# A change to a kernel

A Trainium2 kernel in raw Bass. Each change is traced through the code before it is run; then its result is given, and at the end why.

## The inputs

From the reference program:

~~~python
D_MODEL = 1024
BATCH = 1
SEQ = 256
DEPTH = 2
PLE_DIM = 256
ROPE_THETA = 500000.0
NORM_EPS = 1e-6
Q_BLOCK = 128
DA_HEADS = 4
DA_DQK = 64
DA_DV = 2 * DA_DQK
DA_ROT = DA_DQK // 4
SSD_HEADS = 8
SSD_HEADDIM = 64
SSD_DINNER = SSD_HEADS * SSD_HEADDIM
SSD_GROUPS = 2
SSD_DSTATE = 128
SSD_CONV = 4
SSD_CHUNK = 128
SSD_CONV_DIM = SSD_DINNER + 2 * SSD_GROUPS * SSD_DSTATE
GLA_HEADS = 4
GLA_DK = 64
GLA_DV = 128
GLA_GATE_RANK = 16
GLA_GATE_NORMALIZER = 16.0
GLA_CHUNK = 64
DA_WIDTH = DA_HEADS * DA_DV
GLA_WIDTH = GLA_HEADS * GLA_DV
MIX_WIDTH = DA_WIDTH + SSD_DINNER + GLA_WIDTH
D_FF = -(-8 * D_MODEL // (3 * 256)) * 256
IN_SIZES = (
    DA_HEADS * 2 * DA_DQK,
    DA_HEADS * 2 * DA_DQK,
    DA_WIDTH,
    SSD_DINNER,
    SSD_CONV_DIM,
    SSD_HEADS,
    GLA_HEADS * GLA_DK,
    GLA_HEADS * GLA_DK,
    GLA_WIDTH,
    GLA_WIDTH,
    GLA_GATE_RANK,
)
IN_COLS = sum(IN_SIZES)
IN_SPLITS = tuple(int(v) for v in np.cumsum(IN_SIZES)[:-1])
DEPTH_2 = 4
def setup_inputs(seed=0):
    out = dict(first_inputs(seed))
    for name, value in second_inputs(seed + 1).items():
        if name != "x":
            out[name + "_2"] = value
    return out
def setup_inputs(seed=0):
    import zlib
    import numpy as np
    out = dict(_drawn_inputs(seed))
    spreads = {}
    factors = {'da_q_norm': 5.793,
     'da_k_norm': 5.641,
     'da_lambda_q1': 4.074,
     'da_lambda_k2': 3.647,
     'da_sub_norm': 5.756,
     'ssd_conv_b': 2.928,
     'ssd_norm': 4.26,
     'gla_b_gate': 8.0,
     'gla_norm': 7.303,
     'ffn_norm': 3.312,
     'norm_gain_2': 7.431,
     'moba_qk_gain_2': 8.0,
     'swa_qk_gain_2': 8.0,
     'swa_sinks_2': 200.0}
    for name, (base, spread) in spreads.items():
        noise = np.random.default_rng([zlib.crc32(name.encode()), seed]).standard_normal(out[name].shape)
        drawn = base * np.exp(spread * noise) if base else spread * noise
        out[name] = __import__('jax').numpy.asarray(drawn.astype(out[name].dtype))
    for name, factor in factors.items():
        out[name] = (out[name] * factor).astype(out[name].dtype)
    return out
~~~

## The kernel

This version passes the check below. Parts that the changes do not touch are left out, as marked.

~~~python
import math
from contextlib import ExitStack
import numpy as np
import concourse.bass as bass
from concourse import mybir
F32 = mybir.dt.float32
F32R = mybir.dt.float32r
BF16 = mybir.dt.bfloat16
I32 = mybir.dt.int32
ALU = mybir.AluOpType
ACT = mybir.ActivationFunctionType
AX = mybir.AxisListType.X
P = 128
D = 1024
KT = D // P
S = 256
TT = S // P
FF = 2816
NF = FF // P
# ... lines 20 to 24 left out
OFF_Z, OFF_X, OFF_B, OFF_C, OFF_DT = 1536, 2048, 2560, 2816, 3072
OFF_GQ, OFF_GK, OFF_GV, OFF_GG, OFF_LR = 3080, 3336, 3592, 4104, 4616
# ... lines 27 to 29 left out
def constants():
# ... lines 31 to 60 left out
    at, cols = {}, 0
    for name, a in parts.items():
        at[name] = (cols, cols + a.shape[1])
        cols += a.shape[1]
    return np.concatenate([a.astype(np.float32) for a in parts.values()], 1), at
ATT_STEP = dict(v_copied=1, pv_done=1, y_ready=1, scores=2, qk_ready=1, y_high=1)
NORMED = dict(qk_sq=1, qk_ss=1, qk_rs=1, qk_n=1, qk_rot=1, negmax=2, exps=2)
KINDS = {
    "da": dict(ATT_STEP, **NORMED, p_ready=1, p_tr=1, pt_ready=1, y_sq=1, y_ss=1, y_rs=1, y_whole=1),
    "moba": dict(ATT_STEP, **NORMED, p_ready=2, p_tr=2, pt_ready=2),
    "swa": dict(ATT_STEP, **NORMED, p_ready=2, p_tr=2, pt_ready=2),
    "sb": dict(ATT_STEP, s_read=2, sb_log=2, sb_spm=2, sb_later=2, sb_la=2, sb_exp=2, pt_ready=2),
}
SSD = dict.fromkeys("""ssd_z ssd_conv ssd_act ssd_cum ssd_cumc ssd_xtok ssd_cb ssd_xe ssd_st ssd_m ssd_stc ssd_y ssd_yg
                       ssd_sq ssd_ss ssd_rs ssd_yn ssd_yh ssd_yl""".split(), 2) | dict(ssd_dif=4, ssd_dec=4)
GLA = dict.fromkeys("""gla_u gla_ls gla_scan gla_ked gla_e gla_ev gla_dec gla_kee gla_tr gla_kt gla_att gla_attm gla_states
                       gla_st gla_o gla_oc gla_sq gla_ss gla_rs gla_yn gla_yh gla_yl""".split(), 2)
# ... lines 78 to 83 stand in the diff
N_UNITS = len(MIX_UNITS)
ADA_SLOTS = 4
ADA_BLOCK = ADA_SLOTS * P
ADA_BLOCKS = 6 * D // ADA_BLOCK
SLOT_MIX, SLOT_PLE, SLOT_ADA, SLOT_FF, SLOT_SMALL = 0, 2, 4, 8, 11
N_SLOTS = 15
PART_DOWN = 4
PART_LAST = 2
PART_SECOND = 3
def split_index(what, f):
    if what == "down":
        return 3 * f + (4 if f < NF - 1 else 2) if isinstance(f, int) else 3 * f + 4
    if isinstance(f, int) and f == 0:
# ... lines 97 to 103 stand in the diff
    return (lambda i: i), (lambda i: True)
def query_part(att, i):
    return PART_SECOND if att == "swa" and i % 2 else 0
def schedule():
    phases, at = [], {}
    def phase(kind, counts, **more):
        phases.append((kind, dict(at), more))
        for k, v in counts.items():
            at[k] = at.get(k, 0) + v
    def slots(base, uses):
        return {f"slot{base + n}": u for n, u in enumerate(uses)}
    def split(uses):
        return {f"{k}{n}": u for n, u in enumerate(uses) for k in ("slot", "high", "unit_done")}
    def norm(split="", **more):
        counts = dict(squares=4, sumsq=1, rstd=1)
        if split != "ffn" or more["stack"] == 1:
            counts.update(h_ready=KT)
        if more["gain"][0] == "two":
            counts.update(h_scaled=KT)
        if split:
            counts.update(h_high=KT, h_parts=KT)
        if split == "ffn":
            counts.update(w_high=1, **slots(SLOT_MIX + 1, [1]))
        phase("norm", counts, split=split, **more)
    def first_units(counts):
        for k, v in dict(w_high=3, **slots(SLOT_MIX, [1]), **slots(SLOT_FF, [1, 1])).items():
            counts[k] = counts.get(k, 0) + v
        return counts
    def attention(kind, n, **more):
        counts = {k: v * n for k, v in KINDS[kind].items()}
        counts.update(split([n] * 4))
        if kind != "da":
            first_units(counts)
# ... lines 137 to 143 stand in the diff
        counts = dict(silu_ready=NF, mid=NF, mid_high=NF, mid_ready=NF, up_done=NF, down_done=NF,
                      w_high=3 * NF - 4, **slots(SLOT_FF, [NF - 2, NF - 2, NF]))
        if ada is not None:
            counts.update(ada_sums=ADA_BLOCKS, ada_stored=ADA_BLOCKS, **slots(SLOT_ADA, [ADA_BLOCKS] * ADA_SLOTS))
        start = dict(at)
        phase("ffn", counts, ada=ada, **more)
        return start
    phase("setup", dict(x_ready=4))
    for l in range(DEPTH):
        norm(gain=("attn", l), split="att", att="da", layer=l)
        if l == 0:
            phase("setup_2", {})
# ... lines 156 to 161 stand in the diff
        ada_at = ffn(ada=l, layer=l, stack=1)
        add(gate=None, last=("down_done", 0))
        phase("ada_units", {}, ada=l, start=ada_at)
        phase("ple", dict(ple_t=1, ple_tc=1, ple_s=KT, ple_d=KT, x_ready=4,
                          **slots(SLOT_SMALL + 2, [4] * 2), **slots(SLOT_PLE, [4] * 2)), layer=l, start=ada_at)
        phase("ada_end", {}, ada=l, start=ada_at)
    ada_at = None
    for l in range(DEPTH_2):
        kind = ("sb", "moba", "swa")[l % 3]
        norm(gain=("two", l, 0), split="att", att=kind, layer=l)
        if ada_at:
            phase("ada_units", {}, ada=l + 1, start=ada_at)
        attention(kind, 8, layer=l)
# ... lines 175 to 185 left out
def two_stacks(nc, a, table_dram, cols, out):
    phases = schedule()
    ctx = ExitStack()
    with ctx:
        ctx.enter_context(nc.allow_non_contiguous_dma(reason="small parameters"))
        def sb(name, shape, dt=F32):
            return ctx.enter_context(nc.sbuf_tensor(name, shape, dt))
        xT = sb("xT", [P, KT, S])
        hT = sb("hT", [P, KT, S])
# ... lines 195 to 197 left out
        wslot = sb("wslot", [P, SLOT_SMALL, D])
# ... lines 199 to 223 left out
        h_hi = sb("h_hi", [P, KT, S], F32R)
        h_lo = sb("h_lo", [P, KT, S], F32R)
        cum = sb("cum", [P, 8])
        wend = sb("wend", [P, 4])
        w_hi = sb("w_hi", [P, PART_DOWN + 1, D], F32R)
        w_lo = sb("w_lo", [P, PART_DOWN + 1, D], F32R)
# ... lines 230 to 261 left out
        w_small = wsmall[:, 0:2, :].rearrange("p a c -> p (a c)")[:, 0:48 * KT].rearrange("p (k c) -> p k c", k=KT)
# ... lines 263 to 273 left out
        bank = ctx.enter_context(nc.psum_tensor("bank", [P, 4, 512], F32))
        names = sorted({k for _, at, _ in phases for k in at if not k.startswith(("slot", "extra", "high", "unit_done"))})
        sem = {k: ctx.enter_context(nc.semaphore(k)) for k in names}
        slot_full = [ctx.enter_context(nc.semaphore(f"slot_full{n}")) for n in range(N_SLOTS)]
        slot_used = [ctx.enter_context(nc.semaphore(f"slot_used{n}")) for n in range(N_SLOTS)]
        slot_high = [ctx.enter_context(nc.semaphore(f"slot_high{n}")) for n in range(4)]
        unit_done = [ctx.enter_context(nc.semaphore(f"unit_done{n}")) for n in range(4)]
# ... lines 281 to 283 left out
        consts_ready = ctx.enter_context(nc.semaphore("consts_ready"))
# ... lines 285 to 294 left out
        def C(name, lo=0, hi=None):
            b, e = cols[name]
            return const[:, b + lo:(e if hi is None else b + hi)]
        def B(n, lo=0, hi=512):
            return bank[:, n, lo:hi]
# ... lines 300 to 352 left out
        def _(sp):
            def unit(w, row_tiles, col, width=P):
                return w[0:row_tiles * P, bass.ds(col, width)].rearrange("(k p) c -> p k c", p=P)
            def mix_slot(n):
                return wslot[:, n, :].rearrange("p (k c) -> p k c", k=KT)
            def load(n, dst, src, uses):
                sp.wait_ge(slot_used[n], uses)
                sp.dma_start(dst, src).then_inc(slot_full[n], 16)
            def ada_unit(ada, n, col, need):
                src = a["ada_w_2"][ada][2 * P * n:2 * P * n + 2 * P, bass.ds(col, ADA_BLOCK)]
                load(SLOT_ADA + n, wslot[:, SLOT_ADA + n, :].rearrange("p (j c) -> p j c", j=2),
                     src.rearrange("(j p) c -> p j c", p=P), need)
            def att_weights(kind, l):
                if kind == "da":
                    return a["w_in"][l], a["w_out"][l], (OFF_DA_Q, OFF_DA_K, OFF_DA_V)
                return a[kind + "_w_in_2"][l // 3], a[kind + "_w_out_2"][l // 3], (0, D, D + P if kind == "swa" else 2 * D)
            def kv_load(w, n, kv, need):
                src = unit(w, KT, D + P * (n - 1) + 64 * kv, 64)
# ... lines 371 to 376 stand in the diff
                return [a[n][l] for n in names]
            def first_units(stack, l, used):
                for n, w in enumerate(ffn_weights(stack, l)[0:2]):
                    load(SLOT_FF + n, mix_slot(SLOT_FF + n), unit(w, KT, 0), used[n] + 1)
            def third_unit(stack, l, used):
                load(0, mix_slot(0), unit(ffn_weights(stack, l)[0], KT, P), used + 1)
            for kind, at, ph in phases:
                u = [at.get(f"slot{n}", 0) for n in range(N_SLOTS)]
                if kind == "norm" and ph["split"] == "ffn":
                    _, wu, _ = ffn_weights(ph["stack"], ph["layer"])
                    load(1, mix_slot(1), unit(wu, KT, P), u[1] + 1)
# ... lines 388 to 394 left out
                elif kind == "att":
                    w, wo, offs = att_weights(ph["att"], ph["layer"])
# ... lines 397 to 407 left out
                    else:
                        group, fresh = grouping(ph["att"], n)
                        def pair(i, c):
                            if i < n and ph["att"] != "swa":
                                load(c, mix_slot(c), unit(w, KT, offs[c] + P * i), u[c] + i + 1)
                            elif i < n and c == 0:
                                load(0, mix_slot(0), unit(w, KT, P * i), u[0] + i + 1)
                            elif i < n and fresh(i):
# ... lines 416 to 421 left out
                        for i in range(n - 1):
# ... lines 423 to 425 left out
                            load(3, wslot[:, 3, :], wo[P * i:P * i + P, :], u[3] + i + 1)
                            if i == 0 and ph["att"] != "da":
# ... lines 428 to 454 stand in the diff
                    wg, wu, wd = ffn_weights(ph["stack"], ph["layer"])
                    ada = ph["ada"]
                    g_s, u_s, d_s = SLOT_FF, SLOT_FF + 1, SLOT_FF + 2
                    def two_steps(cols, rows, need, acol, aneed):
                        for b in range(2):
                            if cols[b] is not None:
                                load(g_s, mix_slot(g_s), unit(wg, KT, cols[b]), need[b])
                                load(u_s, mix_slot(u_s), unit(wu, KT, cols[b]), need[2 + b])
                            load(d_s, wslot[:, d_s, :], wd[bass.ds(rows[b], P), :], need[4 + b])
                            if ada is not None:
# ... lines 465 to 469 left out
                    with sp.Fori(1, NF // 2 - 1) as i:
                        cols = [sp.snap((2 * i + b) * P + P) for b in range(2)]
                        rows = [sp.snap((2 * i + b) * P) for b in range(2)]
                        need = [sp.snap(2 * i + (base[n] + n % 2 + n // 4)) for n in range(6)]
# ... lines 474 to 486 left out
                elif kind == "ple":
                    l = ph["layer"]
                    with sp.Fori(0, KT // 2) as i:
                        col = [sp.snap((2 * i + b) * P) for b in range(2)]
                        need = [sp.snap(i + u[SLOT_PLE + b] + 1) for b in range(2)]
# ... lines 492 to 496 left out
            sp.wait_ge(rows_ready, 1)
            sp.dma_start(out[0].rearrange("(t p) d -> p t d", p=P), x_rows[:, :, :]).then_inc(stored, 16)
            sp.wait_ge(stored, 16)
        @block.tensor
        def _(pe):
            for n in range(N_SLOTS):
                pe.sem_inc(slot_used[n], 1)
            def wk(n, k):
                return wslot[:, n, P * k:P * k + P]
            def three(dst, w, cols, hi, lo, start, stop):
                pe.matmul(dst, w_hi[:, w, cols], hi, start=start, stop=False, skip_group_check=True)
                pe.matmul(dst, w_hi[:, w, cols], lo, start=False, stop=False, skip_group_check=True)
                return pe.matmul(dst, w_lo[:, w, cols], hi, start=False, stop=stop, skip_group_check=True)
            def ada_sum(at, block):
                s = SLOT_ADA + ADA_SLOTS - 1
                pe.wait_ge(slot_used[s], at.get(f"slot{s}", 0) + block + 2)
                pe.wait_ge(consts_ready, 1)
# ... lines 514 to 516 left out
            def k_cols(k):
                return slice(P * k, P * k + P)
            def split_tile(n, part, dst, ready, first=None):
                pe.wait_ge(slot_used[n], ready)
# ... lines 521 to 524 left out
                mm.then_inc(unit_done[n], 1)
# ... lines 526 to 540 left out
            pe.wait_ge(consts_ready, 1)
# ... lines 542 to 545 left out
                    mm = pe.transpose(acc[:, m, P * t:P * t + P], x_rows[:, t, P * m:P * m + P], ident)
            mm.then_inc(x_turned, 1)
            pe.wait_ge(loaded, 16 * len(loads))
# ... lines 549 to 554 stand in the diff
                def project(i, first):
                    split_tile(0, 0, B(0, 0, 256), g("slot0") + i + 2, g("h_parts") - KT if first else None)
                    split_tile(1, 1, B(0, 256, 512), g("slot1") + i + 2)
                def scores(i):
                    pe.wait_ge(sem["qk_ready"], g("qk_ready") + i + 1)
                    for hh in range(2):
                        r = slice(64 * hh, 64 * hh + 64)
                        pe.matmul(bank[:, 2 + hh, 0:256], qk[r, 256:384], qk[r, 0:256], start=True, stop=True)
                        pe.matmul(bank[:, 2 + hh, 256:384], qk[r, 384:512], qk[r, 128:256], start=True, stop=True)\
                            .then_inc(sem["scores"], 1)
                def later_sums(i):
                    for hh in range(2):
                        pe.wait_ge(sem["sb_spm"], g("sb_spm") + 2 * i + hh + 1)
                        pe.matmul(bank[:, 2 + hh, 0:256], C("later"), sm[:, hh, 0:256], start=True, stop=False)
# ... lines 569 to 571 left out
                def values(i):
                    pe.wait_ge(sem["v_copied"], g("v_copied") + i + 1)
                    pe.wait_ge(sem["pt_ready"], g("pt_ready") + 2 * i + 2)
                    for hh in range(2):
                        c = slice(64 * hh, 64 * hh + 64)
                        pe.matmul(bank[c, 3, 0:256], v_sb[:, 0, c], pt[:, hh, 0:256], start=True, stop=False)
                        mm = pe.matmul(bank[c, 3, 128:256], v_sb[:, 1, c], pt[:, hh, 256:384], start=False, stop=True)
                    mm.then_inc(sem["pv_done"], 1)
                def project_v(i, t):
                    if t == 0:
                        pe.wait_ge(slot_full[2], 16 * (g("slot2") + g("extra2") + i + 1))
# ... lines 583 to 587 left out
                    if t == 1:
                        mm.then_inc(slot_used[2], 1)
                def out(i, last=False):
                    pe.wait_ge(slot_used[3], g("slot3") + i + 2)
                    pe.wait_ge(sem["y_ready"], g("y_ready") + i + 1)
                    split_out(PART_DOWN, last).then_inc(unit_done[3], 1)
# ... lines 594 to 612 left out
            def ahead(ph, at):
# ... lines 614 to 617 left out
                def project(i, n, lo=0, hi=KT):
                    if lo == 0:
                        pe.wait_ge(slot_used[n], g(f"slot{n}") + (group(i) if n else i) + 2)
                    part = n if n else query_part(att, i)
# ... lines 622 to 625 left out
                    if hi == KT:
                        mm.then_inc(unit_done[n], 1)
                def project_v(i):
                    loads = 32 if att == "swa" else 16
                    pe.wait_ge(slot_full[2], 16 * (g("slot2") + g("extra2")) + loads * (group(i) + 1))
# ... lines 631 to 638 left out
                    mm.then_inc(slot_used[2], 1)
# ... lines 640 to 661 left out
                def turn_weights(i):
                    if i + 1 < n and fresh(i + 1):
                        pe.wait_ge(sem["v_copied"], g("v_copied") + group(i + 1) + 1)
                    for hh in range(heads):
                        pe.wait_ge(sem["p_ready"], g("p_ready") + heads * i + hh + 1)
                        for b in range(3):
                            mm = pe.transpose(bank[:, 2 + hh, P * b:P * b + P], pr[:, hh, P * b:P * b + P], ident)
                        mm.then_inc(sem["p_tr"], 1)
                def values(i):
                    width = P // heads
                    v = P * (group(i) % 2)
                    pe.wait_ge(sem["v_copied"], g("v_copied") + group(i) + 1)
                    pe.wait_ge(sem["pt_ready"], g("pt_ready") + heads * i + heads)
                    pe.wait_ge(sem["qk_ready"], g("qk_ready") + min(i + 2, n))
                    for hh in range(heads):
                        c, d = slice(width * hh, width * hh + width), slice(v + width * hh, v + width * hh + width)
                        pe.matmul(bank[c, 1, 0:256], v_sb[:, 0, d], pt[:, hh, 0:256], start=True, stop=False)
                        mm = pe.matmul(bank[c, 1, 128:256], v_sb[:, 1, d], pt[:, hh, 256:384], start=False, stop=True)
                    mm.then_inc(sem["pv_done"], 1)
                def out_sums(i):
                    pe.wait_ge(sem["y_sq"], g("y_sq") + i + 1)
                    pe.matmul(B(1, 256, 512), C("ones"), ysq[:, 0:256], start=True, stop=True).then_inc(sem["y_ss"], 1)
                def out(i, last=False):
# ... lines 685 to 690 stand in the diff
                project_v(0)
                turn(0)
                project(1, 0)
# ... lines 694 to 699 stand in the diff
                        norm_sums(i + 1)
                    if i:
                        out(i - 1)
                    if more and fresh(i + 1):
                        project_v(i + 1)
                    if more:
                        turn(i + 1)
                    if much and fresh(i + 2):
                        project(i + 2, 0)
                        turn_weights(i)
                        project(i + 2, 1, 0, 3)
                        values(i)
                        project(i + 2, 1, 3, 6)
                        if att == "da":
                            out_sums(i)
                        project(i + 2, 1, 6)
                    elif much:
                        project(i + 2, 0, 0, 6)
                        turn_weights(i)
                        project(i + 2, 0, 6)
                        values(i)
# ... lines 721 to 740 stand in the diff
                    for t in range(TT):
                        dst = B(b, 256 * t, 256 * t + 256)
                        for k in range(KT):
                            hi, lo = h_hi[:, k, P * t:P * t + P], h_lo[:, k, P * t:P * t + P]
                            w, rest = w_hi[:, part:part + 2, k_cols(k)], w_lo[:, part:part + 2, k_cols(k)]
                            pe.matmul(dst, hi, w, start=(k == 0), stop=False, skip_group_check=True)
                            pe.matmul(dst, lo, w, start=False, stop=False, skip_group_check=True)
                            mm = pe.matmul(dst, hi, rest, start=False, stop=(k == KT - 1), skip_group_check=True)
                    mm.then_inc(sem["mix_done"], 2)
                def out(u, j, y, last=False):
                    part = split_unit(u)
                    c = slice(256 * j, 256 * j + 256)
                    for m in range(KT):
                        mm = three(acc[:, m, :], part, k_cols(m), y[0][:, c], y[1][:, c], False, False)
                        tile_added(mm, m, last)
# ... lines 756 to 766 stand in the diff
                    for t in range(TT):
                        mm = pe.transpose(B(2, 8 * t, 8 * t + 8), dt_sb[:, P * t:P * t + P], const[32:40, c:c + 8])
# ... lines 769 to 772 left out
                def ssd_sums(gr):
# ... lines 774 to 778 left out
                    da = dts[:, 7, 8 * gr:8 * gr + 8]
                    pe.matmul(B(3, 16, 24), C("upto"), da, start=True, stop=True)
# ... lines 781 to 844 left out
                def gla_values(gr):
# ... lines 846 to 848 left out
                    for hh in range(2):
                        d = slice(64 * hh, 64 * hh + 64)
                        for t in range(TT):
                            pe.matmul(bank[:, hh, 256 + P * t:384 + P * t], v_sb[:, t, P * hh:P * hh + P], attm[:, hh, P * t:P * t + P],
                                      start=True, stop=False)
                            for c in ((1,) if t == 0 else (2, 3)):
                                mm = pe.matmul(bank[:, hh, 256 + 64 * c:320 + 64 * c], st[d, P * (c - 1):P * c],
                                               qk[d, 64 * c:64 * c + 64], start=False, stop=(c != 2))
                    mm.then_inc(sem["gla_o"], 1)
# ... lines 858 to 867 stand in the diff
                tile(4, 2, 0)
                tile(5, 2, 1)
# ... lines 870 to 921 left out
            for kind, at, ph in phases:
# ... lines 923 to 935 left out
                elif kind == "ffn":
# ... lines 937 to 940 left out
                    def up(f, b):
                        for n in range(2):
                            s = SLOT_FF + n
                            pe.wait_ge(slot_used[s], g(f"slot{s}") + f)
# ... lines 945 to 947 left out
                    def first_two():
                        for s in (SLOT_FF, SLOT_FF + 1, 0):
                            pe.wait_ge(slot_used[s], g(f"slot{s}") + 1)
# ... lines 951 to 957 left out
                        pe.wait_ge(slot_used[1], g("slot1") + 1)
# ... lines 959 to 961 left out
                    def down(f, b, part=PART_DOWN, last=False):
                        s = SLOT_FF + 2
                        pe.wait_ge(slot_used[s], g(f"slot{s}") + f + 2)
# ... lines 965 to 993 left out
                elif kind == "ple":
# ... lines 995 to 1002 left out
                    def ple_tile(i, b, reused):
# ... lines 1004 to 1006 left out
                        pe.wait_ge(slot_full[s], 16 * (g(f"slot{s}") + i + 1))
# ... lines 1008 to 1010 left out
                        mm.then_inc(slot_used[s], 1)
                        s = SLOT_SMALL + 2 + b
                        pe.wait_ge(slot_full[s], 16 * (g(f"slot{s}") + i + 1))
# ... lines 1014 to 1016 left out
                        mm.then_inc(slot_used[s], 1)
                    ple_tile(0, 0, False)
                    pe.wait_ge(sem["ada_stored"], ph["start"].get("ada_stored", 0) + ADA_BLOCKS - 1)
# ... lines 1020 to 1030 left out
        def _(act):
# ... lines 1032 to 1035 left out
            def copy(dst, src):
                return act.activation(dst, src, ACT.Copy)
# ... lines 1038 to 1052 left out
            def mix_high(n, part, loads):
                act.wait_ge(slot_full[n], loads)
                copy(w_hi[:, part, :], wslot[:, n, :]).then_inc(slot_high[n], 1)
            def unit_loads(at, att, n, i):
                return 16 * (at.get(f"slot{n}", 0) + at.get(f"extra{n}", 0)) + (32 if att == "swa" and n == 1 else 16) * (i + 1)
# ... lines 1058 to 1063 stand in the diff
                def whole(i, prior, more):
                    if i is not None:
                        act.wait_ge(unit_done[1], g("unit_done1") + i + 1)
                        copy(qk[:, :], B(0)).then_inc(sem["qk_ready"], 1)
                    if prior is not None:
# ... lines 1069 to 1072 left out
                        copy(y_hi[:, 0:256], B(3, 0, 256)).then_inc(sem["y_high"], 1)
                    if i is None:
                        return
                    act.wait_ge(slot_used[2], g("slot2") + i + 2)
                    copy(v_sb[:, :, 0:P], B(1, 256, 512).rearrange("p (t d) -> p t d", t=TT)).then_inc(sem["v_copied"], 1)
# ... lines 1078 to 1086 left out
                    if prior is not None:
                        act.wait_ge(unit_done[3], g("unit_done3") + i)
# ... lines 1089 to 1096 left out
            def ahead(ph, at):
# ... lines 1098 to 1101 left out
                def square(i):
                    last, width = (1, 512) if fresh(i) else (0, 256)
                    act.wait_ge(unit_done[last], g(f"unit_done{last}") + (group(i) if fresh(i) else i) + 1)
# ... lines 1105 to 1109 left out
                def v_copy(i):
                    v = P * (group(i) % 2)
                    act.wait_ge(slot_used[2], g("slot2") + group(i) + 2)
                    copy(v_sb[:, :, v:v + P], bank[:, 2:4, 384:512]).then_inc(sem["v_copied"], 1)
# ... lines 1114 to 1131 left out
                def y_high(i):
                    act.wait_ge(sem["y_whole"], g("y_whole") + i + 1)
                    copy(y_hi[:, 0:256], y_sb[:, 0:256]).then_inc(sem["y_high"], 1)
                ff_high = lambda c: high(SLOT_FF + c, c, 16 * (g(f"slot{SLOT_FF + c}") + 1))
                def next_high(i):
                    if i < n:
                        qk_high(i)
# ... lines 1139 to 1144 stand in the diff
                    act.wait_ge(sem["pv_done"], g("pv_done") + i + 1)
                    if att == "da":
# ... lines 1147 to 1152 stand in the diff
                v_copy(0)
                square(1)
                if att == "swa":
                    qk_high(2)
                for i in range(n):
                    more, much = i + 1 < n, i + 2 < n
                    if i and att == "da":
                        y_root(i - 1)
                        y_high(i - 1)
                    if more:
# ... lines 1163 to 1166 left out
                    if i:
                        act.wait_ge(unit_done[3], g("unit_done3") + i)
# ... lines 1169 to 1173 left out
                    for hh in range(heads):
                        act.wait_ge(sem["p_tr"], g("p_tr") + heads * i + hh + 1)
                        copy(pt[:, hh, :], bank[:, 2 + hh, 0:384]).then_inc(sem["pt_ready"], 1)
# ... lines 1177 to 1181 left out
                if att == "da":
                    y_root(n - 1)
                    y_high(n - 1)
                else:
                    high(0, 2, unit_loads(at, att, 0, n))
# ... lines 1187 to 1200 stand in the diff
                def gate_exps(gr):
                    after("gla_scan", gr + 1)
# ... lines 1203 to 1206 left out
                def ssd_silu(gr):
                    act.preload_act_table(ACT.Silu)
                    after("mix_done", 6 * gr + 6)
# ... lines 1210 to 1226 left out
                def y_high(name, gr, y):
                    after(name + "_yn", gr + 1)
                    copy(y[0], y_sb[:, :]).then_inc(sem[name + "_yh"], 1)
                def gla_v(gr):
                    after("mix_done", 16 + 8 * gr)
                    copy(v_sb[:, :, :], B(1).rearrange("p (t d) -> p t d", t=TT))
                def gla_silu(gr):
                    act.preload_act_table(ACT.Silu)
                    after("mix_done", 20 + 8 * gr)
# ... lines 1236 to 1238 left out
                    after("gla_oc", gr + 1)
                    act.activation(ysq[:, :], y_sb[:, :], ACT.Square).then_inc(sem["gla_sq"], 1)
# ... lines 1241 to 1248 stand in the diff
                unit_high(2)
                unit_high(3)
# ... lines 1251 to 1256 left out
                unit_high(4)
                gate_log(0)
                unit_high(5)
                gate_exps(0)
                for u in (6, 7, 8):
                    unit_high(u)
# ... lines 1263 to 1313 left out
            for kind, at, ph in phases:
# ... lines 1315 to 1353 left out
                elif kind == "ffn":
                    act.preload_act_table(ACT.Silu)
                    def step(f, b, more=True, first=False):
# ... lines 1357 to 1366 left out
                        copy(mid_hi[:, b, :], mid[:, b, :]).then_inc(sem["mid_high"], 1)
# ... lines 1368 to 1374 left out
                elif kind == "ple":
# ... lines 1376 to 1378 left out
                    copy(qk[:, :], B(2)).then_inc(sem["ple_tc"], 1)
                    act.preload_act_table(ACT.Sigmoid)
                    with act.Fori(0, KT // 2) as i:
                        for b in range(2):
                            s = SLOT_PLE + b
                            act.wait_ge(slot_used[s], g(f"slot{s}") + i + 2)
# ... lines 1385 to 1387 left out
        def _(dve):
# ... lines 1389 to 1393 left out
            dve.memset(attm[:, :, :], 0.0).then_inc(consts_ready, 1)
# ... lines 1395 to 1398 left out
            for n, r in enumerate((P, N_B, 96, 96)):
# ... lines 1400 to 1402 left out
            def low_of(n, part, count):
                dve.wait_ge(slot_high[n], count)
                dve.tensor_tensor(w_lo[:, part, :], wslot[:, n, :], w_hi[:, part, :], ALU.subtract)\
                   .then_inc(slot_used[n], 1)
# ... lines 1407 to 1412 stand in the diff
                mix_low = lambda m, part, i: low_of(m, part, g(f"high{m}") + i + 1)
                def end_weights(i):
                    for hh in range(2):
                        dve.wait_ge(sem["sb_later"], g("sb_later") + 2 * i + hh + 1)
                        dve.tensor_tensor(pr[:, hh, :], lb[:, hh, :], bank[:, 2 + hh, 0:384], ALU.subtract)\
# ... lines 1418 to 1421 left out
                def out_low(i):
                    dve.wait_ge(sem["y_high"], g("y_high") + i + 1)
                    dve.tensor_tensor(y_lo[:, 0:256], B(3, 0, 256), y_hi[:, 0:256], ALU.subtract).then_inc(sem["y_ready"], 1)
                def whole(i, prior, more):
                    if prior is not None:
# ... lines 1427 to 1457 left out
            def ahead(ph, at):
# ... lines 1459 to 1527 left out
                def y_low(i):
                    dve.wait_ge(sem["y_high"], g("y_high") + i + 1)
                    dve.tensor_tensor(y_lo[:, 0:256], y_sb[:, 0:256] if att == "da" else B(1, 0, 256), y_hi[:, 0:256],
                                      ALU.subtract).then_inc(sem["y_ready"], 1)
                ff_low = lambda c: low(SLOT_FF + c, c, g("w_high") + c + 1)
                def next_low(i):
                    if i < n:
                        qk_low(i)
# ... lines 1536 to 1543 stand in the diff
                if att == "swa":
                    qk_low(2)
                for i in range(n):
                    more = i + 1 < n
                    if i and att == "da":
# ... lines 1549 to 1551 left out
                    if more:
# ... lines 1553 to 1556 left out
                    if more:
# ... lines 1558 to 1568 left out
            def ada_unit(at, ada, i, n, waits):
                s = SLOT_ADA + n
                for j in range(2):
                    k = 2 * n + j
                    dve.drain()
                    if j == 0:
                        dve.wait_ge(slot_full[s], 16 * (at.get(f"slot{s}", 0) + i + 1))
                    w, c = wslot[:, s, ADA_BLOCK * j:ADA_BLOCK * j + ADA_BLOCK], c_act[:, k:k + 1]
# ... lines 1577 to 1582 left out
                last.then_inc(slot_used[s], 1)
            def ada_store(at, ada, block):
                dve.wait_ge(sem["ada_sums"], at.get("ada_sums", 0) + block + 1)
                c = ADA_SLOTS * block
                dve.tensor_tensor(mod[:, ada, bass.ds(c, ADA_SLOTS)], B(3, 0, ADA_SLOTS),
                                  ada_bias[:, ada // 2, bass.ds(48 * (ada % 2) + c, ADA_SLOTS)], ALU.add)\
                   .then_inc(sem["ada_stored"], 1)
# ... lines 1590 to 1600 stand in the diff
                    per_group = lambda ap: ap.rearrange("p (g h) -> p g h", g=2).unsqueeze(2).broadcast_to([P, 2, TT, 4])
                    after("mix_dt", 1)
# ... lines 1603 to 1622 left out
                    dve.tensor_tensor(both(da), both(dt), per_group(a_neg[:, l, :]), ALU.mult).then_inc(sem["ssd_da"], 1)
                def gate(gr):
# ... lines 1625 to 1633 left out
                    dve.tensor_tensor(chunks(rs2[:, 256:512]), chunks(bc)[:, :, 63:64].broadcast_to([P, 4, 64]), chunks(bc),
                                      ALU.subtract).then_inc(sem["gla_ked"], 1)
# ... lines 1636 to 1704 left out
                def y_low(name, gr, y):
                    after(name + "_yh", gr + 1)
                    dve.tensor_tensor(y[1], y_sb[:, :], y[0], ALU.subtract).then_inc(sem[name + "_yl"], 1)
# ... lines 1708 to 1730 left out
                def gla_copied(gr):
                    after("gla_o", gr + 1)
                    dve.tensor_copy(two(y_sb[:, :]), bank[:, 0:2, 256:512]).then_inc(sem["gla_oc"], 1)
                def gla_normed(gr):
                    after("gla_rs", gr + 1)
# ... lines 1736 to 1743 stand in the diff
                unit_low(4)
                gate(0)
                unit_low(5)
                convolve(0, 1)
                unit_low(6)
                unit_low(7)
                differences(0)
                ssd_tokens(0)
                unit_low(8)
                ssd_state(0)
                ssd_weights(0)
                unit_low(9)
                ssd_gated(0)
                unit_low(10)
# ... lines 1758 to 1802 left out
            for kind, at, ph in phases:
                g = lambda k: at.get(k, 0)
                if kind == "norm":
# ... lines 1806 to 1828 left out
                    if shifted and ph["split"] == "att":
                        for k in range(KT):
                            dve.tensor_scalar(hT[:, k, :], sqT[:, k, :], shift(k), None, ALU.add).then_inc(sem["h_ready"], 1)
# ... lines 1832 to 1871 left out
                elif kind == "add":
                    name, freed = ph["last"]
                    done = slot_used[int(name[4:])] if name[:4] == "slot" else \
                        unit_done[int(name[9:])] if name[:4] == "unit" else sem[name]
                    for q in range(4):
# ... lines 1877 to 1883 left out
                        else:
                            l, part = ph["gate"]
# ... lines 1886 to 1889 left out
                elif kind == "ffn":
                    ada = ph["ada"]
                    def step(f, b, i, more=True, waits=True, first=False):
# ... lines 1893 to 1900 left out
                        dve.tensor_tensor(mid_lo[:, b, :], mid[:, b, :], mid_hi[:, b, :], ALU.subtract).then_inc(sem["mid_ready"], 1)
# ... lines 1902 to 1923 left out
                elif kind == "ple":
                    with dve.Fori(0, KT // 2) as i:
                        for b in range(2):
                            s = SLOT_SMALL + 2 + b
                            dve.wait_ge(slot_used[s], g(f"slot{s}") + i + 2)
# ... lines 1929 to 1962 left out
~~~

## The check

Each version is built for the chip and then run in the instruction-level simulator with its race detector on. The run must end, and the outputs must be finite and agree with the reference within bounds. A version can fail by a data race, a semaphore race, a deadlock, NaN or inf, wrong values, a read of memory that it has not written, or a refusal by the build. The simulator fills memory that was never written with NaN and refuses most reads of bytes that still belong to an earlier tile.

## Change 1, to the kernel above

~~~diff
--- before.py
+++ after.py
@@ -78,6 +78,7 @@
 MIX = SSD | GLA | dict(mix_small=1, mix_turned=1, mix_dt=1, mix_pgk=1, ssd_u=1, ssd_ln=1, ssd_da=1)
 MIX_SLOTS = 8
 MIX_PARTS = 5
+MIX_FIRST = (3, 0, 1, 4, 2)
 MIX_UNITS = tuple(("ssd", 0, n) for n in range(6)) + tuple(("ssd", 1, n) for n in range(6)) + \
     (("out", 0, 0), ("out", 0, 1)) + tuple(("gla", 0, n) for n in range(6)) + (("out", 1, 0), ("out", 1, 1)) + \
     tuple(("gla", 1, n) for n in range(6)) + (("out", 2, 0), ("out", 2, 1), ("out", 3, 0), ("out", 3, 1))
@@ -97,7 +98,9 @@
         return 0 if what == "gate" else 1
     return 3 * f - (1 if what == "gate" else 0)
 def mix_part(u):
-    return (u + 3) % MIX_PARTS
+    return MIX_FIRST[u] if u < MIX_PARTS else (u + 3) % MIX_PARTS
+def mix_prior(u):
+    return max([v for v in range(u) if mix_part(v) == mix_part(u)], default=None)
 def grouping(att, n):
     if att == "swa":
         return (lambda i: i // (n // 2)), (lambda i: i % (n // 2) == 0)
@@ -137,7 +140,7 @@
         if kind == "swa":
             counts.update(extra1=2, extra2=2, slot1=2, high1=2, unit_done1=2, slot2=2, v_copied=2)
         counts.update(high2=0, unit_done2=0)
-        phase("att", counts, att=kind, n=n, **more)
+        phase("att", counts, att=kind, n=n, next={}, **more)
     def add(**more):
         phase("add", dict(x_ready=4, tiles_done=3), **more)
     def ffn(ada=None, **more):
@@ -156,6 +159,7 @@
         attention("da", 4, layer=l)
         counts = dict(MIX, mix_high=N_UNITS, mix_done=N_UNITS, **slots(SLOT_MIX, [N_UNITS // MIX_SLOTS] * MIX_SLOTS))
         counts.update({f"slot{SLOT_SMALL}": 1, f"extra{SLOT_SMALL}": 1})
+        phases[-1][2]["next"] = dict(at)
         phase("mix", first_units(counts), layer=l)
         add(gate=None, last=("mix_done", 0))
         norm(gain=("ffn", l), split="ffn", layer=l, stack=1)
@@ -371,6 +375,28 @@
                 sp.wait_ge(slot_used[n], need)
                 for half in range(2):
                     sp.dma_start(mix_slot(n)[:, :, 64 * half:64 * half + 64], src).then_inc(slot_full[n], 16)
+            def mix_load(l, i, used):
+                w, wo = a["w_in"][l], a["w_out"][l]
+                what, g, n = MIX_UNITS[i]
+                slot = i % MIX_SLOTS
+                need = used[slot] + i // MIX_SLOTS + 1
+                if what == "out":
+                    row = 512 + 256 * g + P * n
+                    load(slot, wslot[:, slot, :], wo[row:row + P, :], need)
+                    return
+                if what == "ssd":
+                    col = (OFF_X + 256 * g, OFF_X + 256 * g + P, OFF_B + P * g, OFF_C + P * g,
+                           OFF_Z + 256 * g, OFF_Z + 256 * g + P)[n]
+                else:
+                    col = (OFF_GV + 256 * g, OFF_GV + 256 * g + P, OFF_GQ + P * g, OFF_GK + P * g,
+                           OFF_GG + 256 * g, OFF_GG + 256 * g + P)[n]
+                load(slot, mix_slot(slot), unit(w, KT, col), need)
+            def mix_small(l, used):
+                w = a["w_in"][l]
+                sp.wait_ge(consts_ready, 1)
+                sp.wait_ge(slot_used[SLOT_SMALL], used[SLOT_SMALL] + 1)
+                sp.dma_start(w_small[:, :, 0:16], unit(w, KT, OFF_LR, 16)).then_inc(slot_full[SLOT_SMALL], 16)
+                sp.dma_start(w_small[:, :, 32:40], unit(w, KT, OFF_DT, 8)).then_inc(slot_full[SLOT_SMALL], 16)
             def ffn_weights(stack, l):
                 names = ("w_ffn_gate", "w_ffn_up", "w_ffn_down") if stack == 1 else \
                     ("ffn_w_gate_2", "ffn_w_up_2", "ffn_w_down_2")
@@ -428,27 +454,15 @@
                                 first_units(2, l, u[SLOT_FF:SLOT_FF + 2])
                     if ph["att"] != "da":
                         third_unit(2, l, u[0] + n)
+                    else:
+                        mix_small(l, u)
+                        for i in range(2):
+                            mix_load(l, i, [u[0] + n, u[1] + n])
                     load(3, wslot[:, 3, :], wo[P * (n - 1):P * n, :], u[3] + n)
                 elif kind == "mix":
                     l = ph["layer"]
-                    w, wo = a["w_in"][l], a["w_out"][l]
-                    sp.wait_ge(consts_ready, 1)
-                    sp.wait_ge(slot_used[SLOT_SMALL], u[SLOT_SMALL] + 1)
-                    sp.dma_start(w_small[:, :, 0:16], unit(w, KT, OFF_LR, 16)).then_inc(slot_full[SLOT_SMALL], 16)
-                    sp.dma_start(w_small[:, :, 32:40], unit(w, KT, OFF_DT, 8)).then_inc(slot_full[SLOT_SMALL], 16)
-                    for i, (what, g, n) in enumerate(MIX_UNITS):
-                        slot = i % MIX_SLOTS
-                        if what == "out":
-                            row = 512 + 256 * g + P * n
-                            load(slot, wslot[:, slot, :], wo[row:row + P, :], u[slot] + i // MIX_SLOTS + 1)
-                            continue
-                        if what == "ssd":
-                            col = (OFF_X + 256 * g, OFF_X + 256 * g + P, OFF_B + P * g, OFF_C + P * g,
-                                   OFF_Z + 256 * g, OFF_Z + 256 * g + P)[n]
-                        else:
-                            col = (OFF_GV + 256 * g, OFF_GV + 256 * g + P, OFF_GQ + P * g, OFF_GK + P * g,
-                                   OFF_GG + 256 * g, OFF_GG + 256 * g + P)[n]
-                        load(slot, mix_slot(slot), unit(w, KT, col), u[slot] + i // MIX_SLOTS + 1)
+                    for i in range(2, N_UNITS):
+                        mix_load(l, i, u)
                     first_units(1, l, u[SLOT_FF:SLOT_FF + 2])
                     third_unit(1, l, u[0] + N_UNITS // MIX_SLOTS)
                 elif kind == "ffn":
@@ -549,6 +563,23 @@
             for n, rows in enumerate((P, N_B, 96, 96)):
                 mm = pe.transpose(B(2, P * n, P * n + rows), prow[0:rows, n, :], const[0:rows, cols["ident"][0]:cols["ident"][0] + rows])
             mm.then_inc(params_turned, 1)
+            def mix_unit(g, u):
+                n = u % MIX_SLOTS
+                pe.wait_ge(slot_used[n], g(f"slot{n}") + u // MIX_SLOTS + 2)
+                return mix_part(u)
+            def mix_tile(g, u, b, half):
+                part = mix_unit(g, u)
+                for k in range(KT):
+                    mm = three(B(b, 256 * half, 256 * half + 256), part, k_cols(k), h_hi[:, k, :], h_lo[:, k, :],
+                               k == 0, k == KT - 1)
+                mm.then_inc(sem["mix_done"], 1)
+            def mix_small(g, lo, hi):
+                if lo == 0:
+                    pe.wait_ge(slot_full[SLOT_SMALL], 16 * (g(f"slot{SLOT_SMALL}") + g(f"extra{SLOT_SMALL}") + 2))
+                for k in range(lo, hi):
+                    mm = pe.matmul(bank[0:40, 3, 0:256], w_small[:, k, 0:40], hT[:, k, :], start=(k == 0), stop=(k == KT - 1))
+                if hi == KT:
+                    mm.then_inc(slot_used[SLOT_SMALL], 1)
             def stick(ph, at):
                 n = ph["n"]
                 g = lambda k: at.get(k, 0)
@@ -685,6 +716,7 @@
                     pe.wait_ge(slot_used[3], g("slot3") + i + 2)
                     pe.wait_ge(sem["y_ready"], g("y_ready") + i + 1)
                     split_out(PART_DOWN, last).then_inc(unit_done[3], 1)
+                next_g = lambda k: ph["next"].get(k, 0)
                 project(0, 0)
                 project(0, 1)
                 norm_sums(0)
@@ -694,6 +726,16 @@
                 for i in range(n):
                     more, much = i + 1 < n, i + 2 < n
                     scores(i)
+                    if att == "da" and not more:
+                        mix_tile(next_g, 0, 0, 0)
+                        out(i - 1)
+                        turn_weights(i)
+                        mix_tile(next_g, 1, 0, 1)
+                        values(i)
+                        mix_small(next_g, 0, 4)
+                        out_sums(i)
+                        mix_small(next_g, 4, KT)
+                        break
                     if i == 0 and fresh(1):
                         project(1, 1)
                     if more:
@@ -721,20 +763,10 @@
                     else:
                         turn_weights(i)
                         values(i)
-                        if att == "da":
-                            out_sums(i)
                 out(n - 1, att != "da")
             def mix(l, g):
-                def split_unit(u):
-                    n = u % MIX_SLOTS
-                    pe.wait_ge(slot_used[n], g(f"slot{n}") + u // MIX_SLOTS + 2)
-                    return mix_part(u)
-                def tile(u, b, half):
-                    part = split_unit(u)
-                    for k in range(KT):
-                        mm = three(B(b, 256 * half, 256 * half + 256), part, k_cols(k), h_hi[:, k, :], h_lo[:, k, :],
-                                   k == 0, k == KT - 1)
-                    mm.then_inc(sem["mix_done"], 1)
+                split_unit = lambda u: mix_unit(g, u)
+                tile = lambda u, b, half: mix_tile(g, u, b, half)
                 def wide(u, b):
                     part = split_unit(u)
                     split_unit(u + 1)
@@ -756,11 +788,6 @@
                     mm.then_inc(sem["mix_done"], 1)
                 def after(name, n):
                     pe.wait_ge(sem[name], g(name) + n)
-                def small():
-                    pe.wait_ge(slot_full[SLOT_SMALL], 16 * (g(f"slot{SLOT_SMALL}") + g(f"extra{SLOT_SMALL}") + 2))
-                    for k in range(KT):
-                        mm = pe.matmul(bank[0:40, 3, 0:256], w_small[:, k, 0:40], hT[:, k, :], start=(k == 0), stop=(k == KT - 1))
-                    mm.then_inc(slot_used[SLOT_SMALL], 1)
                 def turn_small():
                     after("mix_turned", 1)
                     c = cols["ident"][0] + 32
@@ -858,10 +885,7 @@
                 def gla_squares(gr):
                     after("gla_sq", gr + 1)
                     pe.matmul(B(2), C("ones"), ysq[:, :], start=True, stop=True).then_inc(sem["gla_ss"], 1)
-                small()
-                tile(0, 0, 0)
                 turn_small()
-                tile(1, 0, 1)
                 tile(2, 1, 0)
                 tile(3, 1, 1)
                 after("ssd_u", 1)
@@ -1058,6 +1082,14 @@
             def high(n, part, loads):
                 act.wait_ge(slot_full[n], loads)
                 copy(w_hi[:, part, :], wslot[:, n, :]).then_inc(sem["w_high"], 1)
+            def mix_unit_high(g, u):
+                n = u % MIX_SLOTS
+                act.wait_ge(slot_full[n], 16 * (g(f"slot{n}") + g(f"extra{n}") + u // MIX_SLOTS + 1))
+                if mix_prior(u) is not None:
+                    act.wait_ge(sem["mix_done"], g("mix_done") + mix_prior(u) + 1)
+                elif mix_part(u) == PART_DOWN:
+                    act.wait_ge(unit_done[3], g("unit_done3"))
+                copy(w_hi[:, mix_part(u), :], wslot[:, n, :]).then_inc(sem["mix_high"], 1)
             def stick(ph, at):
                 n = ph["n"]
                 g = lambda k: at.get(k, 0)
@@ -1139,6 +1171,9 @@
                     elif i == n and att == "moba":
                         ff_high(0)
                         ff_high(1)
+                    elif i == n and att == "da":
+                        mix_unit_high(next_g, 0)
+                        mix_unit_high(next_g, 1)
                     elif i < n + 2 and att == "swa":
                         ff_high(i - n)
                 def y_first(i):
@@ -1147,6 +1182,7 @@
                         act.activation(ysq[:, 0:256], B(1, 0, 256), ACT.Square).then_inc(sem["y_sq"], 1)
                     else:
                         copy(y_hi[:, 0:256], B(1, 0, 256)).then_inc(sem["y_high"], 1)
+                next_g = lambda k: ph["next"].get(k, 0)
                 square(0)
                 root(0)
                 qk_high(1)
@@ -1187,14 +1223,7 @@
             def mix(g):
                 def after(name, n):
                     act.wait_ge(sem[name], g(name) + n)
-                def unit_high(u):
-                    n = u % MIX_SLOTS
-                    act.wait_ge(slot_full[n], 16 * (g(f"slot{n}") + g(f"extra{n}") + u // MIX_SLOTS + 1))
-                    if u >= MIX_PARTS:
-                        after("mix_done", u - MIX_PARTS + 1)
-                    elif u == 1:
-                        act.wait_ge(unit_done[3], g("unit_done3"))
-                    copy(w_hi[:, mix_part(u), :], wslot[:, n, :]).then_inc(sem["mix_high"], 1)
+                unit_high = lambda u: mix_unit_high(g, u)
                 def gate_log(gr):
                     after("gla_u", gr + 1)
                     log_one_plus_exp(sm[:, 1, 0:256], gate_u[gr]).then_inc(sem["gla_ls"], 1)
@@ -1241,8 +1270,6 @@
                 def gla_inverse(gr):
                     after("gla_ss", gr + 1)
                     inverse_root(gla_root, B(2), P).then_inc(sem["gla_rs"], 1)
-                unit_high(0)
-                unit_high(1)
                 act.wait_ge(slot_used[SLOT_SMALL], g(f"slot{SLOT_SMALL}") + 2)
                 copy(lr_sb, bank[0:16, 3, 0:256])
                 copy(dt_sb, bank[32:40, 3, 0:256]).then_inc(sem["mix_turned"], 1)
@@ -1407,6 +1434,11 @@
             def low(n, part, count):
                 dve.wait_ge(sem["w_high"], count)
                 dve.tensor_tensor(w_lo[:, part, :], wslot[:, n, :], w_hi[:, part, :], ALU.subtract).then_inc(slot_used[n], 1)
+            def mix_unit_low(g, u):
+                n = u % MIX_SLOTS
+                dve.wait_ge(sem["mix_high"], g("mix_high") + u + 1)
+                dve.tensor_tensor(w_lo[:, mix_part(u), :], wslot[:, n, :], w_hi[:, mix_part(u), :], ALU.subtract)\
+                   .then_inc(slot_used[n], 1)
             def stick(ph, at):
                 n = ph["n"]
                 g = lambda k: at.get(k, 0)
@@ -1536,8 +1568,12 @@
                     elif i == n and att == "moba":
                         ff_low(0)
                         ff_low(1)
+                    elif i == n and att == "da":
+                        mix_unit_low(next_g, 0)
+                        mix_unit_low(next_g, 1)
                     elif i < n + 2 and att == "swa":
                         ff_low(i - n)
+                next_g = lambda k: ph["next"].get(k, 0)
                 qk_normed(0)
                 qk_low(1)
                 qk_turned(0)
@@ -1590,11 +1626,7 @@
             def mix(l, g):
                 def after(name, n):
                     dve.wait_ge(sem[name], g(name) + n)
-                def unit_low(u):
-                    n = u % MIX_SLOTS
-                    after("mix_high", u + 1)
-                    dve.tensor_tensor(w_lo[:, mix_part(u), :], wslot[:, n, :], w_hi[:, mix_part(u), :], ALU.subtract)\
-                       .then_inc(slot_used[n], 1)
+                unit_low = lambda u: mix_unit_low(g, u)
                 def steps():
                     u, ab, e, ln, m, dt, lost, da = (dts[:, n, :] for n in range(8))
                     both = lambda ap: ap.rearrange("p (g t h) -> p g t h", g=2, t=TT)
@@ -1736,8 +1768,7 @@
                     stt(y_sb[:, :], y_sb[:, :], pcol[:, 1, GLA_G + l:GLA_G + l + 1], gla_root)
                     dve.drain()
                     dve.tensor_tensor(two(y_sb[:, :]), two(y_sb[:, :]), silu_g[:, :, :], ALU.mult).then_inc(sem["gla_yn"], 1)
-                for u in range(3):
-                    unit_low(u)
+                unit_low(2)
                 steps()
                 unit_low(3)
                 convolve(0, 0)
~~~

### Trace

1. Hunks in order.
- `MIX_FIRST`, `mix_part`, `mix_prior`: new part map for mix units 0 to 4, plus the latest earlier unit of the same part.
- Schedule: the "att" phase gets `next={}`, filled with `dict(at)` before the mix phase.
- SP: `mix_load` and `mix_small` become helpers; the da phase issues the small loads and mix units 0 and 1 (slots 0, 1, 11), and mix starts at unit 2.
- PE helpers `mix_unit`, `mix_tile`, `mix_small`.
- PE `ahead`: a special last iteration for da with `break`; `out_sums` leaves the `else` branch; `mix` loses `small()`, `tile(0, 0, 0)`, `tile(1, 0, 1)`.
- ACT: `mix_unit_high`, called twice from `next_high(n)` for da; removed from `mix`.
- DVE: `mix_unit_low`, called twice from `next_low(n)`; `mix` keeps `unit_low(2)`.

2. Part map. Units 0..4 take parts 3, 0, 1, 4, 2; unit 5 takes (5+3)%5 = 3, unit 6 takes 4, 7 takes 0, 8 takes 1, 9 takes 2. So `mix_prior` gives 5→0, 6→3, 7→1, 8→2, 9→4, and the waits on `mix_done` are for 1, 4, 2, 3, 5. For later units the prior is u-5, as in the old `u - MIX_PARTS + 1`. Unit 3 is now the one on `PART_DOWN`, and `mix_unit_high` has the `unit_done[3]` wait for it. Consistent.

3. Snapshot. `attention("da", 4, layer=l)` ends in `phase("att", ...)`, which appends and then advances `at`. `phases[-1][2]["next"] = dict(at)` therefore holds the post-attention counts, equal to the `at` copied by the following `phase("mix", ...)`. For slot 0, `next_g("slot0")` is u[0]+4, and the SP need is `[u[0] + n, ...]` + 0 + 1 = u[0]+5. With the initial `sem_inc(slot_used[n], 1)`, that value is reached once the fourth query unit is lowered. The two agree.

4. Does SP block behind the moved loads? After its loop it waits on slot 11, then on slots 0 and 1 at u+5, which need only the low pass of projection unit 3. The last `load(3, ...)` follows, needing u[3]+4, that is three lowered output units. None of these depends on the load behind it.

5. Does `mix_unit_high(next_g, 1)` overwrite part 0 under `project(3, 0)`? Its wait is only `slot_full[1]`. `square(3)` waits `unit_done[1]` ≥ g+4, and PE issues `project(3, 1)` after `project(3, 0)`, with matmuls completing in program order. The call sites of `next_high` and the later `square` calls are left out, so their relative place is not visible; no fault is shown by the printed lines.

6. Bank 3 under `mix_small(next_g, 0, 4)`. For da, p_tr=1 and pt_ready=1 against scores=2, so one combined weight is turned, into bank 2, while scores fill banks 2 and 3. `values(3)` waits for `pt_ready`, which follows `p_tr` and in turn `p_ready`; the softmax reading of bank 3 lies on that chain. `values` also waits `v_copied` for group 3, closing the copy from `bank[:, 2:4, 384:512]`. The intermediate score lines are left out, but the chain points the right way.

7. Now the PE loop of `ahead` for da, n = 4, `fresh` always true, with attention to who still calls `out_sums`.
- i=0: more, much (2<4). Branch `if much and fresh(i + 2)`: `turn_weights(0)`, `values(0)`, `out_sums(0)`.
- i=1: much (3<4). Same branch, `out_sums(1)`.
- i=2: more (3<4), but `i + 2 < n` is 4<4, false. The new block needs `not more`, so it is skipped. The loop reaches `else`.
- i=3: not more. New block, which contains `out_sums(i)`, then `break`.

8. What does i=2 do in `else`? After the change the branch is `turn_weights(i)` and `values(i)` only; the diff deletes `if att == "da":` / `out_sums(i)`. The old branch served both i=2 and i=3. The new block replaces it only for i=3. Question: is `out_sums(2)` issued anywhere else in the loop? The printed body runs unbroken from `scores(i)` to `out(n - 1, att != "da")`, and no other call with i=2 is there. So the matmul into `B(1, 256, 512)` with `.then_inc(sem["y_ss"], 1)` is missing for i=2.

9. Consequence, with counts above the phase base. The schedule says y_ss=1 per step, four in total; PE would give three. After i=2, `y_ss` stands at 2. ACT in iteration 3 starts with `y_root(i - 1)` = `y_root(2)`, whose body is left out; it is the producer of the third `y_rs` and consumes the third sum of squares. `y_high(2)` then waits `y_whole` ≥ 3, and `y_low(2)` waits `y_high` ≥ 3 before incrementing `y_ready`.

10. PE at i=3: `scores(3)`, `mix_tile(next_g, 0, 0, 0)`, then `out(2)`, which waits `sem["y_ready"]` ≥ g+3. The only further `y_ss` increment is `out_sums(3)`, later on the same in-order PE stream, behind `out(2)` and also behind `turn_weights(3)`. So `out(2)` waits for `y_ready` 3, which needs the normalisation of step 2, which needs the third `y_ss`, which sits behind `out(2)`. The cycle is closed.

11. Can a hidden line avoid it? Only if `y_root(2)` did not wait for its own sum. The rows y_ss=1, y_rs=1 and the unique increment in `out_sums` say the count is its handshake.

12. Does the first mix tile itself block before that? It needs `slot_used[0]` ≥ u[0]+6: initial 1, four lows, plus `mix_unit_low(next_g, 0)` in `next_low(4)`. That call must fall in the iteration with i=2 or thereabouts, before the step 3 work; its position is left out. Either way PE does not get past `out(2)`.

13. Weighing. Part map, slot counts and snapshot hold. The lost `out_sums(2)` is met in layer 0, in the first da attention, on every schedule, and is not timing dependent. The possible orderings of steps 5 and 6 show no fault in printed lines. The forecast is a hang: PE at `out(2)` on `y_ready`, ACT at `y_root(2)` on `y_ss`, the rest queued behind them.

Verdict before the run: it deadlocks (chance of passing: 4 in 100).

### Result

The version deadlocked.

~~~text
DeadlockException: Deadlock detected!
simulate(): machine quiescent with 44 timeline(s) still parked — deadlock:
  core 0 I-10172: parked on SemWait { wait: SyncWait { sync_type: semaphore, id: 198, ant_name: Some("y_ss"), wait_mode: sem_ge_imm, wait_value: Some(3), wait_reg: None }, receive_overhead_ns: 8 }
  core 0 I-12494: parked on SemWait { wait: SyncWait { sync_type: semaphore, id: 196, ant_name: Some("y_rs"), wait_mode: sem_ge_imm, wait_value: Some(3), wait_reg: None }, receive_overhead_ns: 7 }
  core 0 I-15657: parked on SemWait { wait: SyncWait { sync_type: semaphore, id: 96, ant_name: Some("barrier_Pool_Activation_PE_DVE_SP_gather"), wait_mode: sem_ge_imm, wait_value: Some(4), wait_reg: None }, receive_overhead_ns: 8 }
  core 0 I-1714: parked on SemWait { wait: SyncWait { sync_type: semaphore, id: 195, ant_name: Some("y_ready"), wait_mode: sem_ge_imm, wait_value: Some(3), wait_reg: None }, receive_overhead_ns: 29 }
[cut]
~~~

## Trying a fix

Steps 8 to 10 found this fault. The waits for `y_ss`, `y_rs` and `y_ready` at 3 are that cycle in layer 0, whose bases are zero: two sums were issued, and the third, `out_sums(2)`, was deleted from the `else` branch. The barrier wait at 4 follows; the message is cut.

~~~diff
--- before.py
+++ after.py
@@ -764,4 +764,6 @@
                         turn_weights(i)
                         values(i)
+                        if att == "da":
+                            out_sums(i)
                 out(n - 1, att != "da")
             def mix(l, g):
~~~

The branch again issues the third sum at i=2, and the new block issues the fourth, so `y_ss` rises by four and `out(2)` can pass. At i=3 the `break` prevents a duplicate. What the hang hid is the second `mix_tile` and the first run of `mix_small` inside attention: banks 0 and 3, and part 0. The printed waits appear to cover these, though several bodies are left out. Chance of passing: 82 in 100.

The patched version passed the check.

The pass confirms that the missing `out_sums(2)` was the only fault the check could find; the patched version was not run on a chip. The patch cures it: the matmul itself comes back, with its increment. It gives up nothing of the change, since the last trip breaks out before that branch. That the barrier wait "follows" rests on a cut message. The moved mix tiles were not tested alone.

## Why change 1 failed

The deciding rule is the code's own counting: the schedule advances `y_ss` by one per step of a `da` attention, and later waits use absolute values, so each of the four trips has to issue its sum. Before the change the shared `else` did so for both i=2 and i=3. A chip would hang too: the Trainium skill's page on debugging hangs lists an unsatisfiable set of semaphore waits as a cause (not run).

The trace in hindsight. Steps 7 and 8 decided it, and step 10 closed the cycle; all three hold. Steps 9 and 11 inferred the left-out body of `y_root`; the parked `y_ss` wait fits that. Step 12's placing of `next_low(4)` was a guess, and steps 5 and 6 rested partly on left-out lines. For those, the patched version keeps the same lines and passes the simulator, which says nothing of the chip.

To carry over. When a change gives the last trip of a pipelined loop its own block and removes a call from the shared branch, list every trip that used that branch and recount the semaphore increments over all trips.
